# A change to a kernel

A Trainium2 kernel in Tile for eight cores. Each change is traced through the code before it is run; then its result is given, and at the end why.

## The inputs

From the reference program:

~~~python
D_MODEL = 1024
BATCH = 1
SEQ = 512
DEPTH = 1
CHUNK = 64
HEAD_DIM = 64
D_MIX = D_MODEL
N_MIXERS = 4
D_GROUP = D_MIX // N_MIXERS
POOL_WINDOWS = (2, 4, 8, 16)
POOL_GROUPS = len(POOL_WINDOWS)
POOL_CH = D_GROUP // POOL_GROUPS
B_HEADS = D_GROUP // HEAD_DIM
B_LEFT_CHUNKS = 8
B_BAND = (B_LEFT_CHUNKS + 1) * CHUNK
REL_CLIP = 128
C_HEADS = D_GROUP // HEAD_DIM
C_KV_HEADS = 2
C_GRP = C_HEADS // C_KV_HEADS
C_WINDOW = 128
C_WIN_CHUNKS = C_WINDOW // CHUNK
C_BAND = C_WIN_CHUNKS * CHUNK
SGU_GROUPS = 4
SGU_CH = D_GROUP // SGU_GROUPS
SGU_LEN = 128
IN_WIDTHS = (D_GROUP,
             D_GROUP, D_GROUP, D_GROUP,
             C_HEADS * HEAD_DIM, C_KV_HEADS * HEAD_DIM, C_KV_HEADS * HEAD_DIM,
             D_GROUP, D_GROUP)
D_IN = sum(IN_WIDTHS)
IN_SPLITS = [int(s) for s in np.cumsum(IN_WIDTHS)[:-1]]
PEER_HEADS = 8
N_KEYS = 128
N_EXPERTS = N_KEYS * N_KEYS
PEER_TOPK = 16
D_QUERY = 256
D_SUBKEY = D_QUERY // 2
PEER_BLOCK = 128
LN_EPS = 1e-5
NEG = -1e30
def setup_float32(seed: int = 0) -> dict:
    key = jax.random.key(0)
    ks = jax.random.split(key, 24)
    nrm = lambda k, shape, s: jax.random.normal(k, shape, jnp.float32) * s
    L = DEPTH
    return {
        "x": nrm(ks[0], (BATCH, SEQ, D_MODEL), 1.0),
        "ln_in_g": 1.0 + nrm(ks[1], (D_MODEL,), 0.02),
        "ln_in_b": nrm(ks[2], (D_MODEL,), 0.02),
        "w_in": nrm(ks[3], (L, D_MODEL, D_IN), D_MODEL ** -0.5),
        "w_out": nrm(ks[4], (L, D_MIX, D_MODEL), D_MIX ** -0.5 * BETA),
        "pool_lin": nrm(ks[5], (L, POOL_GROUPS, POOL_CH, POOL_CH), POOL_CH ** -0.5),
        "pool_scale": 1.0 + nrm(ks[6], (L, D_GROUP), 0.1),
        "rel_bias": nrm(ks[7], (L, B_HEADS, 2 * REL_CLIP + 1), 0.3),
        "sinks": nrm(ks[8], (L, C_HEADS), 0.5),
        "sgu_ln_g": 1.0 + nrm(ks[9], (L, D_GROUP), 0.02),
        "sgu_ln_b": nrm(ks[10], (L, D_GROUP), 0.02),
        "sgu_w": nrm(ks[11], (L, SGU_GROUPS, SGU_LEN, SGU_LEN), SGU_LEN ** -0.5),
        "sgu_b": 1.0 + nrm(ks[12], (L, SGU_GROUPS, SGU_LEN), 0.01),
        "ln1_g": 1.0 + nrm(ks[13], (L, D_MODEL), 0.02),
        "ln1_b": nrm(ks[14], (L, D_MODEL), 0.02),
        "peer_wq": nrm(ks[15], (L, D_MODEL, PEER_HEADS * D_QUERY), D_MODEL ** -0.5),
        "peer_keys": nrm(ks[16], (L, PEER_HEADS, 2, N_KEYS, D_SUBKEY), D_SUBKEY ** -0.5),
        "expert_u": nrm(ks[17], (L, N_EXPERTS, D_MODEL), D_MODEL ** -0.5),
        "expert_v": nrm(ks[18], (L, N_EXPERTS, D_MODEL), BETA),
        "ln2_g": 1.0 + nrm(ks[19], (L, D_MODEL), 0.02),
        "ln2_b": nrm(ks[20], (L, D_MODEL), 0.02),
    }
def setup_float32(seed=0):
    import zlib
    import numpy as np
    out = dict(_drawn_inputs(seed))
    spreads = {}
    factors = {'sinks': 19.925,
     'sgu_ln_g': 16.424,
     'sgu_ln_b': 10.895,
     'sgu_b': 15.246,
     'ln2_g': 22.858,
     'ln2_b': 23.714,
     'rel_bias': 2.915}
    for name, (base, spread) in spreads.items():
        noise = np.random.default_rng([zlib.crc32(name.encode()), seed]).standard_normal(out[name].shape)
        drawn = base * np.exp(spread * noise) if base else spread * noise
        out[name] = __import__('jax').numpy.asarray(drawn.astype(out[name].dtype))
    for name, factor in factors.items():
        out[name] = (out[name] * factor).astype(out[name].dtype)
    return out
def setup_inputs():
    return {k: jnp.asarray(v).astype(jnp.bfloat16) for k, v in setup_float32(0).items()}
~~~

## The kernel

This version passes the check below.

~~~python
import numpy as np
import ml_dtypes
from contextlib import ExitStack
from concourse import mybir, bass
BF = mybir.dt.bfloat16
F32 = mybir.dt.float32
I32 = mybir.dt.int32
AF = mybir.ActivationFunctionType
OP = mybir.AluOpType
AX = mybir.AxisListType
GR = [list(range(8))]
ALPHA = 2.0 ** 0.25
EPS = 1e-5
NEG = -1e30
ALLC = ("core_a", "core_b", "hbm")
RECTS = ((0, 2, 16), (2, 2, 5), (4, 4, 3), (8, 8, 1))
def input_shard_spec():
    return {
        "peer_wq": (None, None, ALLC),
        "peer_keys": (None, ALLC, None, None, None),
        "expert_u": (None, ALLC, None),
        "expert_v": (None, ALLC, None),
    }
def _tables():
    band = np.zeros((8, 128, 4, 64), np.float32)
    alibi = np.zeros((8, 2, 64, 2, 128), np.float32)
    maskb = np.zeros((8, 128, 512), np.float32)
    sgum = np.zeros((8, 128, 128), np.float32)
    i = np.arange(64)
    for c in range(8):
        for g, w in enumerate((2, 4, 8, 16)):
            for t in range(64):
                tg = 64 * c + t
                n = min(tg + 1, w)
                for s in range(128):
                    sg = 64 * c - 64 + s
                    if sg >= 0 and tg - n < sg <= tg:
                        band[c, s, g, t] += 1.0 / n
                band[c, 64 + t, g, t] -= 1.0
        p = np.arange(128)
        dist = np.abs(64 + i[:, None] - p[None, :]).astype(np.float32)
        for b in range(2):
            for g in range(2):
                h = 2 * b + g
                al = -(2.0 ** (-8.0 * (h + 1.0) / 4)) * dist
                if c == 0:
                    al = np.where(p[None, :] < 64, NEG, al)
                alibi[c, g, :, b, :] = al
        maskb[c, :, 64 * (c + 1):] = NEG
        par = c % 2
        for t in range(64):
            if par:
                sgum[c, t, :64 + t + 1] = 1.0
            else:
                sgum[c, t, 64:64 + t + 1] = 1.0
    tab = np.concatenate([band.reshape(8, 128, 256), alibi.reshape(8, 128, 256), maskb, sgum], axis=2)
    ident = np.eye(128, dtype=np.float32)
    sel = np.zeros((128, 176), np.float32)
    for r in range(8):
        for t in range(16):
            sel[16 * r + t, 112 + t] = 1.0
    const = np.concatenate([ident, sel], axis=1)
    bf = ml_dtypes.bfloat16
    return tab.reshape(1024, 1152).astype(bf), const.astype(bf)
def kernel(tc, ins, outs):
    nc = tc.nc
    with tc.manual_schedule():
        _body(tc, nc, ins, outs)
def _body(tc, nc, ins, outs):
    V, S, P, T, D = nc.vector, nc.scalar, nc.gpsimd, nc.tensor, nc.sync
    tab_np, const_np = _tables()
    tab_d = nc.inline_tensor(tab_np, name="ptab")
    const_d = nc.inline_tensor(const_np, name="pconst")
    ext_d = nc.dram_tensor("extbias", [4, 1024], BF)
    apid = S.partition_id()
    pid = D.partition_id()
    par = pid % 2
    with ExitStack() as es:
        sb = es.enter_context(tc.sbuf_pool(name="sb", bufs=1))
        psA = es.enter_context(tc.psum_pool(name="psA", bufs=4))
        psB = es.enter_context(tc.psum_pool(name="psB", bufs=2))
        def ps1(dt=F32):
            return psA.tile([128, 512] if dt == F32 else [128, 1024], dt, name="ps1", tag="ps1")
        def ps2():
            return psB.tile([128, 1024], F32, name="ps2", tag="ps2")
        def t_(name, shape, dt=BF):
            return sb.tile(shape, dt, name=name)
        epool = tc.sbuf_pool(name="early", bufs=1)
        ep = epool.__enter__()
        def e_(name, shape, dt=BF):
            return ep.tile(shape, dt, name=name)
        def gb_(name, i):
            return sb.tile([128, 1024], BF, name=name, tag="gb%d" % i)
        bigA = t_("bigA", [128, 16, 1024])
        bigB = t_("bigB", [128, 16, 1024])
        UT = t_("UT", [128, 8, 2048])
        wo = sb.tile([128, 8, 1024], BF, name="wo", tag="wo")
        wq = t_("wq", [128, 8, 256])
        w = bigA[:].rearrange("p a b -> p (a b)").rearrange("p (k c) -> p k c", k=8)
        U = bigB
        Vx = bigA
        HW = bigB[:].rearrange("p a b -> p (a b)")
        H = HW[:, 0:8192].rearrange("p (i t) -> p i t", i=16)
        W = HW[:, 8192:16384].rearrange("p (i t) -> p i t", i=16)
        wrm = e_("wrm", [128, 512])
        V.memset(wrm[:], 0.0)
        vecs = e_("vecs", [128, 128])
        P.memset(vecs[:], 0.0)
        mhalf = t_("mhalf", [128, 1], F32)
        P.memset(mhalf[:], -0.5)
        xs = e_("xs", [128, 1024])
        S.dma_start(out=xs[64:128, :], in_=ins["x"][0, bass.ds(apid * 64, 64), :])
        S.dma_start(out=xs[0:64, :], in_=ins["x"][0, bass.ds(((apid + 7) % 8) * 64, 64), :])
        for r, n in ((0, "ln_in_g"), (8, "ln_in_b")):
            S.dma_start(out=vecs[r:r + 8, :], in_=ins[n].rearrange("(k p) -> k p", p=128))
        for r, n in ((16, "ln1_g"), (24, "ln1_b")):
            S.dma_start(out=vecs[r:r + 8, :], in_=ins[n][0].rearrange("(k p) -> k p", p=128))
        S.dma_start(out=vecs[32:34, :], in_=ins["pool_scale"][0].rearrange("(k p) -> k p", p=128))
        ext = e_("ext", [4, 1024])
        D.dma_start(out=ext[:, 383:640], in_=ins["rel_bias"][0])
        const = t_("const", [128, 304])
        D.dma_start(out=const[:], in_=const_d[:, :])
        ident = const[:, 0:128]
        w_in_v = ins["w_in"][0].rearrange("(k p) c -> p k c", p=128)
        def load_w(c0, c1):
            for kh in range(2):
                D.dma_start(out=w[:, 4 * kh:4 * kh + 4, c0:c1], in_=w_in_v[:, 4 * kh:4 * kh + 4, c0:c1])
        load_w(512, 1024)
        tab = e_("tab", [128, 1152])
        D.dma_start(out=tab[:], in_=tab_d[bass.ds(pid * 128, 128), :])
        band = tab[:, 0:256]
        alibi = tab[:, 256:512]
        maskb = tab[:, 512:1024]
        sgum = tab[:, 1024:1152]
        slng = e_("slng", [128, 256])
        slnb = e_("slnb", [128, 256])
        D.dma_start(out=slng[:], in_=ins["sgu_ln_g"][0].partition_broadcast(128))
        D.dma_start(out=slnb[:], in_=ins["sgu_ln_b"][0].partition_broadcast(128))
        load_w(1536, 2048)
        P.tensor_copy(ext[:, 0:383], ext[:, 383:384].to_broadcast([4, 383]))
        P.tensor_copy(ext[:, 640:1024], ext[:, 639:640].to_broadcast([4, 384]))
        D.dma_start(out=ext_d[:, :], in_=ext[:])
        wsl = e_("wsl", [128, 4, 128])
        V.memset(wsl[:], 0.0)
        D.dma_start(out=wsl[0:64, :, 0:64],
                    in_=ins["sgu_w"][0, :, bass.ds(par * 64, 64), 0:64].rearrange("g t s -> t g s"))
        D.dma_start(out=wsl[0:64, :, 64:128],
                    in_=ins["sgu_w"][0, :, bass.ds(par * 64, 64), bass.ds(par * 64, 64)].rearrange("g t s -> t g s"))
        sgb = e_("sgb", [128, 4, 64])
        V.memset(sgb[:], 0.0)
        D.dma_start(out=sgb[0:1, :, :],
                    in_=bass.AP(tensor=ins["sgu_b"], offset=par * 64, ap=[[512, 1], [128, 4], [1, 64]]))
        load_w(0, 512)
        toep = e_("toep", [128, 2, 512])
        for e in range(2):
            src = bass.AP(tensor=ext_d, offset=pid * 64 + 1024 * e, ap=[[1, 64], [2048, 2], [1, 512]])
            D.dma_start(out=toep[64 * e:64 * e + 64, :, :], in_=src)
        load_w(1024, 1536)
        sinkb = t_("sinkb", [128, 2])
        for g in range(2):
            src = bass.AP(tensor=ins["sinks"], offset=g, ap=[[0, 64], [2, 2]])
            D.dma_start(out=sinkb[64 * g:64 * g + 64, :], in_=src, allow_slow_non_contiguous=True)
        lin = e_("lin", [128, 2, 128])
        V.memset(lin[:], 0.0)
        for e in range(2):
            D.dma_start(out=lin[64 * e:64 * e + 64, :, 64 * e:64 * e + 64],
                        in_=ins["pool_lin"][0, e::2].rearrange("g c d -> c g d"))
        wo_v = ins["w_out"][0].rearrange("(k p) c -> p k c", p=128)
        for k0, k1 in ((0, 2), (4, 6), (6, 8), (2, 4)):
            D.dma_start(out=wo[:, k0:k1, :], in_=wo_v[:, k0:k1, :])
        gin = gb_("gin", 0)
        bin_ = gb_("bin_", 1)
        D.dma_start(out=gin[:], in_=ins["ln_in_g"][:].partition_broadcast(128))
        D.dma_start(out=bin_[:], in_=ins["ln_in_b"][:].partition_broadcast(128))
        wq_v = ins["peer_wq"][0].rearrange("(k p) c -> p k c", p=128)
        keys = t_("keys", [128, 2, 128])
        u_v = ins["expert_u"][0].rearrange("(i j) d -> j i d", j=128)
        for i in range(4):
            D.dma_start(out=U[:, 2 * i:2 * i + 2, :], in_=u_v[:, 2 * i:2 * i + 2, :])
        D.dma_start(out=wq[:], in_=wq_v)
        D.dma_start(out=keys[:], in_=ins["peer_keys"][0, 0].rearrange("z n d -> n z d"))
        for i in range(4, 8):
            D.dma_start(out=U[:, 2 * i:2 * i + 2, :], in_=u_v[:, 2 * i:2 * i + 2, :])
        v_v = ins["expert_v"][0].rearrange("(i j) d -> j i d", j=128)
        yT = e_("yT", [128, 10, 128])
        V.memset(yT[:], 0.0)
        ydf = e_("ydf", [128, 2, 64], F32)
        bq = e_("bq", [128, 2, 128])
        V.memset(bq[:], 0.0)
        cq = e_("cq", [128, 2, 128])
        V.memset(cq[:], 0.0)
        ones = t_("ones", [128, 128])
        V.memset(ones[:], 1.0)
        L = t_("L", [128, 4, 128])
        V.memset(L[:], 0.0)
        identf = t_("identf", [128, 128], F32)
        V.tensor_copy(identf[:], ident)
        identa = t_("identa", [128, 128], F32)
        V.tensor_scalar(identa[:], ident, ALPHA, None, op0=OP.mult)
        for i in range(22):
            wp = ps1()
            T.matmul(wp[:], wrm[:, 0:128], wrm[:], start=True, stop=True)
        vps = ps1(BF)
        T.transpose(vps[:, 0:128], vecs[:], ident)
        vecT = t_("vecT", [128, 128], F32)
        V.tensor_copy(vecT[:], vps[:, 0:128])
        cnt = [0]
        def ln_mv(src, n, sep=None):
            cnt[0] += 1
            q = cnt[0]
            m = (n + 511) // 512
            st = t_("st%d" % q, [128, m, 6], F32)
            mv = t_("mv%d" % q, [128, 2], F32)
            rs = t_("rs%d" % q, [128, 1], F32)
            for j in range(m):
                V.bn_stats(st[:, j, :], src[:, j * 512:min(n, j * 512 + 512)])
            V.bn_aggr(mv[:], st[:])
            V.tensor_scalar(rs[:], mv[:, 1:2], EPS, None, op0=OP.add)
            P.tensor_tensor(rs[:], rs[:], mhalf[:], op=OP.pow)
            return mv, rs
        mv, rs = ln_mv(xs, 1024)
        xh = e_("xh", [128, 1024], F32)
        xT = e_("xT", [128, 8, 128])
        xTf = e_("xTf", [128, 8, 128], F32)
        tps = []
        V.tensor_scalar(xh[:], xs[:], mv[:, 0:1], rs[:], op0=OP.subtract, op1=OP.mult)
        for hf in range(2):
            tp = ps1()
            for k in range(4 * hf, 4 * hf + 4):
                T.transpose(tp[:, 128 * (k % 4):128 * (k % 4) + 128], xh[:, 128 * k:128 * k + 128], identf[:])
            tps.append(tp)
        for k in range(4):
            V.tensor_scalar(xT[:, k, :], tps[0][:, 128 * k:128 * k + 128], vecT[:, k:k + 1], vecT[:, 8 + k:9 + k], op0=OP.mult, op1=OP.add)
        for k in range(4, 8):
            S.activation(xT[:, k, :], tps[1][:, 128 * (k - 4):128 * (k - 4) + 128], AF.Identity, bias=vecT[:, 8 + k:9 + k], scale=vecT[:, k:k + 1])
        def nat(p, c0, c1, xx=(0,)):
            n = len(xx) * 8
            for j, x_ in enumerate(xx):
                for k in range(8):
                    T.matmul(p, (xTl if x_ else xT)[:, k, :], w[:, k, c0:c1], start=(j + k == 0), stop=(8 * j + k == n - 1))
        def tra(out, lh, rh):
            for k in range(8):
                T.matmul(out, lh(k), rh(k), start=(k == 0), stop=(k == 7))
        own = lambda k: xT[:, k, 64:128]
        pay1 = e_("pay1", [128, 384])
        kp = ps1()
        for b in range(2):
            tra(kp[:, 64 * b:64 * b + 64], lambda k: w[:, k, 512 + 128 * b:640 + 128 * b], own)
        vp = ps1()
        nat(vp[:, 0:256], 768, 1024)
        S.copy(pay1[:, 0:128], kp[:, 0:128])
        V.tensor_copy(pay1[:, 128:384], vp[:, 0:256])
        ag1 = e_("ag1", [128, 8, 384])
        with tc.collective(replica_groups=GR, shared_outs=[ag1[:]], sems=1) as cc:
            inc = cc.remote_dma_broadcast_einops(ag1[:], pay1[:], remote_sem=cc.sems[0], repeat="R p f -> S p R f")
            cc.wait_inc(cc.sems[0], inc, acquire=[ag1[:]])
        for k in range(4):
            V.tensor_scalar(xTf[:, k, :], tps[0][:, 128 * k:128 * k + 128], vecT[:, k:k + 1], vecT[:, 8 + k:9 + k], op0=OP.mult, op1=OP.add)
        for k in range(4, 8):
            S.activation(xTf[:, k, :], tps[1][:, 128 * (k - 4):128 * (k - 4) + 128], AF.Identity, bias=vecT[:, 8 + k:9 + k], scale=vecT[:, k:k + 1])
        xTl = e_("xTl", [128, 8, 128])
        V.tensor_tensor(xTl[:], xTf[:], xT[:], op=OP.subtract)
        dvp = ps1()
        nat(dvp[:, 0:256], 1792, 2048, (0, 1))
        dv = e_("dv", [128, 256], F32)
        S.activation(dv[:], dvp[:, 0:256], AF.Gelu)
        dup = ps1()
        for b in range(2):
            for j, xx in enumerate((xT, xTl)):
                for k in range(8):
                    T.matmul(dup[:, 64 * b:64 * b + 64], w[:, k, 1536 + 128 * b:1664 + 128 * b], xx[:, k, 64:128], start=(j + k == 0), stop=(j == 1 and k == 7))
        du = e_("du", [128, 2, 64], F32)
        S.activation(du[:].rearrange("p b t -> p (b t)"), dup[:, 0:128], AF.Gelu)
        mvs, rss = ln_mv(dv, 256)
        P.tensor_tensor(wsl[0:64], wsl[0:64], sgum[0:64].unsqueeze(1).to_broadcast([64, 4, 128]), op=OP.mult)
        wt_ps = ps1(BF)
        for g in range(4):
            T.transpose(wt_ps[:, 128 * g:128 * g + 128], wsl[:, g, :], ident)
        dvg = e_("dvg", [128, 256], F32)
        V.scalar_tensor_tensor(dvg[:], dv[:], mvs[:, 0:1], slng[:], op0=OP.subtract, op1=OP.mult)
        V.scalar_tensor_tensor(dvg[:], dvg[:], rss[:], slnb[:], op0=OP.mult, op1=OP.add)
        vn = e_("vn", [128, 256])
        vnl = e_("vnl", [128, 256])
        V.tensor_copy(vn[:], dvg[:])
        wT = e_("wT", [128, 4, 64])
        V.tensor_copy(wT[:], wt_ps[:, 0:512].rearrange("p (g t) -> p g t", g=4)[:, :, 0:64])
        V.tensor_tensor(vnl[:], dvg[:], vn[:], op=OP.subtract)
        biasm = e_("biasm", [128, 2, 512], F32)
        P.tensor_tensor(biasm[:], toep[:, :, ::-1], maskb.unsqueeze(1).to_broadcast([128, 2, 512]), op=OP.add)
        qp = ps1()
        for b in range(2):
            tra(qp[:, 64 * b:64 * b + 64], lambda k: w[:, k, 256 + 128 * b:384 + 128 * b], own)
        ap_ = ps1()
        nat(ap_[:, 0:256], 0, 256)
        for e in range(2):
            sl = slice(64 * e, 64 * e + 64)
            S.mul(bq[sl, :, sl], qp[sl, 0:128].rearrange("p (b t) -> p b t", b=2), 0.125)
        a_sb = e_("a_sb", [128, 256])
        S.copy(a_sb[:], ap_[:, 0:256])
        mx = ps1()
        for b in range(2):
            wr = wT[:, 2 * b:2 * b + 2, :].rearrange("p g t -> p (g t)")
            o = mx[:, 128 * b:128 * b + 128]
            T.matmul(o, vn[:, 128 * b:128 * b + 128], wr, start=True, stop=False)
            T.matmul(o, ones[:], sgb[:, 2 * b:2 * b + 2, :].rearrange("p g t -> p (g t)"), start=False, stop=False)
            T.matmul(o, vnl[:, 128 * b:128 * b + 128], wr, start=False, stop=True)
        def dsl(src, e):
            sl = slice(64 * e, 64 * e + 64)
            return src[sl, 0:256].rearrange("p (b t) -> p b t", b=2)[:, :, sl]
        for e in range(2):
            sl = slice(64 * e, 64 * e + 64)
            V.tensor_tensor(ydf[sl], du[sl], dsl(mx, e), op=OP.mult)
        V.tensor_copy(yT[:, 6:8, 64:128], ydf[:])
        V.tensor_tensor(yT[:, 8:10, 64:128], ydf[:], yT[:, 6:8, 64:128], op=OP.subtract)
        pp = ps1()
        for b in range(2):
            T.matmul(pp[:, 128 * b:128 * b + 128], a_sb[:, 128 * b:128 * b + 128], band[:, 128 * b:128 * b + 128], start=True, stop=True)
        pT = e_("pT", [128, 2, 64])
        for e in range(2):
            S.copy(pT[64 * e:64 * e + 64], dsl(pp, e))
        ya = ps1()
        for b in range(2):
            T.matmul(ya[:, 64 * b:64 * b + 64], lin[:, b, :], pT[:, b, :], start=True, stop=True)
        for b in range(2):
            S.activation(yT[:, b, 64:128], ya[:, 64 * b:64 * b + 64], AF.Copy, scale=vecT[:, 32 + b:33 + b])
        s_b = biasm
        P_b = e_("P_b", [128, 2, 512])
        mb = t_("mb", [128, 2], F32)
        sumb = t_("sumb", [128, 2], F32)
        nmb = t_("nmb", [128, 2], F32)
        def b_scores(b):
            sp_ = ps1()
            T.matmul(sp_[:], bq[:, b, :], ag1[:, :, 64 * b:64 * b + 64], start=True, stop=True)
            V.tensor_tensor_reduce(s_b[:, b, :], sp_[:], biasm[:, b, :], 1.0, -3e38, OP.add, OP.max, mb[:, b:b + 1])
            V.tensor_scalar(nmb[:, b:b + 1], mb[:, b:b + 1], -1.0, None, op0=OP.mult)
            S.activation(P_b[:, b, :], s_b[:, b, :], AF.Exp, bias=nmb[:, b:b + 1], accum_out=sumb[:, b:b + 1])
        cqp = ps1()
        for b in range(2):
            tra(cqp[:, 64 * b:64 * b + 64], lambda k: w[:, k, 1024 + 128 * b:1152 + 128 * b], own)
        for e in range(2):
            sl = slice(64 * e, 64 * e + 64)
            V.tensor_scalar(cq[sl, :, sl], cqp[sl, 0:128].rearrange("p (b t) -> p b t", b=2), 0.125, None, op0=OP.mult)
        wck = e_("wck", [128, 2, 8, 128])
        for b in range(2):
            P.tensor_copy(wck[:, b].rearrange("p k (r c) -> p k r c", r=2),
                          w[:, :, 1280 + 64 * b:1344 + 64 * b].unsqueeze(2).to_broadcast([128, 8, 2, 64]))
        cvp = ps1()
        nat(cvp[:, 0:128], 1408, 1536)
        ckp = ps1()
        for b in range(2):
            tra(ckp[:, 128 * b:128 * b + 128], lambda k: wck[:, b, k, :], lambda k: xT[:, k, :])
        ck = e_("ck", [128, 2, 128])
        S.copy(ck[:].rearrange("p b t -> p (b t)"), ckp[:, 0:256])
        cv2 = e_("cv2", [128, 2, 2, 64])
        V.tensor_copy(cv2[:], cvp[:, 0:128].rearrange("p (b d) -> p b d", b=2).unsqueeze(2).to_broadcast([128, 2, 2, 64]))
        sc_ps = ps1()
        for b in range(2):
            T.matmul(sc_ps[:, 128 * b:128 * b + 128], cq[:, b, :], ck[:, b, :], start=True, stop=True)
        s_c = e_("s_c", [128, 2, 128], F32)
        mc = t_("mc", [128, 2], F32)
        for b in range(2):
            V.tensor_tensor_reduce(s_c[:, b, :], sc_ps[:, 128 * b:128 * b + 128], alibi[:, 128 * b:128 * b + 128], 1.0, -3e38, OP.add, OP.max, mc[:, b:b + 1])
        dsk = t_("dsk", [128, 2], F32)
        V.tensor_tensor(mc[:], mc[:], sinkb[:], op=OP.max)
        V.tensor_tensor(dsk[:], sinkb[:], mc[:], op=OP.subtract)
        nmc = t_("nmc", [128, 2], F32)
        V.tensor_scalar(nmc[:], mc[:], -1.0, None, op0=OP.mult)
        Pc = e_("Pc", [128, 2, 128])
        sumc = t_("sumc", [128, 2], F32)
        for b in range(2):
            S.activation(Pc[:, b, :], s_c[:, b, :], AF.Exp, bias=nmc[:, b:b + 1], accum_out=sumc[:, b:b + 1])
        S.activation(dsk[:], dsk[:], AF.Exp)
        b_scores(0)
        b_scores(1)
        V.tensor_tensor(sumc[:], sumc[:], dsk[:], op=OP.add)
        V.reciprocal(sumc[:], sumc[:])
        for b in range(2):
            V.tensor_scalar(Pc[:, b, :], Pc[:, b, :], sumc[:, b:b + 1], None, op0=OP.mult)
        pct_ps = ps1(BF)
        for b in range(2):
            T.transpose(pct_ps[:, 128 * b:128 * b + 128], Pc[:, b, :], ident)
        PcT = e_("PcT", [128, 2, 128])
        S.copy(PcT[:].rearrange("p b t -> p (b t)"), pct_ps[:, 0:256])
        oc = ps1()
        for b in range(2):
            T.matmul(oc[:, 128 * b:128 * b + 128], cv2[:, b].rearrange("p r d -> p (r d)"), PcT[:, b, :], start=True, stop=True)
        def diag(blk, src, eng):
            for e in range(2):
                f = V.tensor_copy if eng == 0 else S.copy
                f(yT[64 * e:64 * e + 64, blk:blk + 2, 64:128], dsl(src, e))
        x0 = t_("x0", [128, 1024], F32)
        P.tensor_tensor(x0[:], xh[:], gin[:], op=OP.mult)
        P.tensor_tensor(x0[:], x0[:], bin_[:], op=OP.add)
        mix = ps2()
        def mixmm(ks, first=False, last=False):
            for hf in range(2):
                hs = slice(512 * hf, 512 * hf + 512)
                if first:
                    T.matmul(mix[:, hs], identa[:], x0[:, hs], start=True, stop=False)
                for k in ks:
                    T.matmul(mix[:, hs], yT[:, k, :], wo[:, k if k < 8 else k - 2, hs], start=False, stop=(last and k == ks[-1]))
        mixmm((0, 1, 6, 7, 8, 9), first=True)
        PbT = e_("PbT", [128, 2, 4, 128])
        for b in range(2):
            V.reciprocal(sumb[:, b:b + 1], sumb[:, b:b + 1])
            V.tensor_scalar(P_b[:, b, :], P_b[:, b, :], sumb[:, b:b + 1], None, op0=OP.mult)
            pt_ = ps1(BF)
            for t in range(4):
                T.transpose(pt_[:, 128 * t:128 * t + 128], P_b[:, b, 128 * t:128 * t + 128], ident)
            (S.copy if b else V.tensor_copy)(PbT[:, b].rearrange("p t q -> p (t q)"), pt_[:, 0:512])
        diag(4, oc, 1)
        mixmm((4, 5))
        ob = ps1()
        for b in range(2):
            for t in range(4):
                T.matmul(ob[:, 128 * b:128 * b + 128], ag1[:, 2 * t + 1, 128 + 128 * b:256 + 128 * b], PbT[:, b, t, :], start=(t == 0), stop=(t == 3))
        diag(2, ob, 0)
        mixmm((2, 3), last=True)
        mv1, rs1 = ln_mv(mix, 1024)
        nm1 = t_("nm1", [128, 1], F32)
        V.scalar_tensor_tensor(nm1[:], mv1[:, 0:1], -1.0, rs1[:], op0=OP.mult, op1=OP.mult)
        zh = xh
        V.tensor_scalar(zh[:, 0:512], mix[:, 0:512], mv1[:, 0:1], rs1[:], op0=OP.subtract, op1=OP.mult)
        S.activation(zh[:, 512:1024], mix[:, 512:1024], AF.Identity, bias=nm1[:], scale=rs1[:])
        x1o = t_("x1o", [128, 8, 64])
        zps = []
        for hf in range(2):
            zp = ps1()
            for k in range(4 * hf, 4 * hf + 4):
                T.transpose(zp[:, 128 * (k % 4):128 * (k % 4) + 128], zh[:, 128 * k:128 * k + 128], identf[:])
            zps.append(zp)
        for k in range(4):
            V.tensor_scalar(x1o[:, k, :], zps[0][:, 128 * k + 64:128 * k + 128], vecT[:, 16 + k:17 + k], vecT[:, 24 + k:25 + k], op0=OP.mult, op1=OP.add)
        for k in range(4, 8):
            S.activation(x1o[:, k, :], zps[1][:, 128 * (k - 4) + 64:128 * (k - 4) + 128], AF.Identity, bias=vecT[:, 24 + k:25 + k], scale=vecT[:, 16 + k:17 + k])
        g1 = gb_("g1", 0)
        b1 = gb_("b1", 1)
        D.dma_start(out=g1[:], in_=ins["ln1_g"][0].partition_broadcast(128))
        D.dma_start(out=b1[:], in_=ins["ln1_b"][0].partition_broadcast(128))
        for i in range(8):
            D.dma_start(out=Vx[:, 2 * i:2 * i + 2, :], in_=v_v[:, 2 * i:2 * i + 2, :])
        x1T = t_("x1T", [128, 8, 8, 64])
        with tc.collective(replica_groups=GR, shared_outs=[x1T[:]], sems=1) as cc:
            inc = cc.remote_dma_broadcast_einops(x1T[:], x1o[:], remote_sem=cc.sems[0], repeat="R p k t -> S p R k t")
            cc.wait_inc(cc.sems[0], inc, acquire=[x1T[:]])
        x1 = x0
        P.tensor_tensor(x1[:], zh[:], g1[:], op=OP.mult)
        P.tensor_tensor(x1[:], x1[:], b1[:], op=OP.add)
        epool.__exit__(None, None, None)
        post = es.enter_context(tc.sbuf_pool(name="post", bufs=1, reuse_waits="tile"))
        work = es.enter_context(tc.sbuf_pool(name="work", bufs=2, reuse_waits="tile"))
        def p_(name, shape, dt=BF):
            return post.tile(shape, dt, name=name)
        iotaJ = p_("iotaJ", [128, 128, 16])
        P.iota(iotaJ[:], pattern=[[1, 128], [0, 16]], base=0, channel_multiplier=0, allow_small_or_imprecise_dtypes=True)
        iotaR = p_("iotaR", [128, 128])
        P.iota(iotaR[:], pattern=[[1, 128]], base=0, channel_multiplier=0, allow_small_or_imprecise_dtypes=True)
        iotaI = p_("iotaI", [128, 128], I32)
        P.iota(iotaI[:], pattern=[[1, 128]], base=0, channel_multiplier=0)
        keysT = p_("keysT", [128, 2, 128], F32)
        kps = ps1(BF)
        for zz in range(2):
            T.transpose(kps[:, 128 * zz:128 * zz + 128], keys[:, zz, :], ident)
        S.copy(keysT[:].rearrange("p z n -> p (z n)"), kps[:, 0:256])
        for i in range(16):
            up = ps1(BF)
            for k in range(8):
                T.transpose(up[:, 128 * k:128 * k + 128], U[:, i, 128 * k:128 * k + 128], ident)
            dst = UT[:, :, 128 * i:128 * i + 128]
            (V.tensor_copy if i % 5 in (0, 2, 4) else S.copy)(dst, up[:].rearrange("p (k e) -> p k e", k=8))
        qT = post.tile([128, 2, 512], F32, name="qT", tag="qT")
        for zz in range(2):
            qps = ps1()
            for k in range(8):
                T.matmul(qps[:], wq[:, k, 128 * zz:128 * zz + 128], x1T[:, :, k, :], start=(k == 0), stop=(k == 7))
            if zz:
                V.tensor_copy(qT[:, zz, 0:256], qps[:, 0:256])
                S.copy(qT[:, zz, 256:512], qps[:, 256:512])
            else:
                V.tensor_copy(qT[:, zz, :], qps[:])
        sps = ps2()
        for zz in range(2):
            for tt in range(4):
                o = 512 * zz + 128 * tt
                T.matmul(sps[:, o:o + 128], qT[:, zz, 128 * tt:128 * tt + 128], keysT[:, zz, :], start=True, stop=True)
        def u_block(i):
            hp = ps1()
            for k in range(8):
                T.matmul(hp[:], UT[:, k, 128 * i:128 * i + 128], x1T[:, :, k, :], start=(k == 0), stop=(k == 7))
            S.activation(H[:, i, :], hp[:], AF.Gelu)
        sc = p_("sc", [128, 8, 128], I32)
        top = p_("top", [128, 8, 16], F32)
        tmp = p_("tmp", [128, 2, 128], F32)
        for zz in range(2):
            V.scalar_tensor_tensor(sc[:, 4 * zz:4 * zz + 4, :], sps[:, 512 * zz:512 * zz + 512].bitcast(I32).rearrange("p (a n) -> p a n", a=4), -128,
                                   iotaI[:].unsqueeze(1).to_broadcast([128, 4, 128]), op0=OP.bitwise_and, op1=OP.bitwise_or)
            for a in range(4 * zz, 4 * zz + 4, 2):
                for j in range(2):
                    V.max(top[:, a + j, 0:8], sc[:, a + j, :].bitcast(F32))
                for j in range(2):
                    V.match_replace(tmp[:, j, :], top[:, a + j, 0:8], sc[:, a + j, :].bitcast(F32), -3e38)
                for j in range(2):
                    V.max(top[:, a + j, 8:16], tmp[:, j, :])
        topi = top[:].bitcast(I32)
        ti = p_("ti", [128, 8, 16], I32)
        V.tensor_scalar(ti[:, 0:4, :], topi[:, 0:4, :], 127, 7, op0=OP.bitwise_and, op1=OP.logical_shift_left)
        V.tensor_scalar(ti[:, 4:8, :], topi[:, 4:8, :], 127, None, op0=OP.bitwise_and)
        mx1 = p_("mx1", [128, 8], F32)
        V.tensor_scalar(mx1[:], top[:, :, 0], 0.03125, None, op0=OP.add)
        td = p_("td", [128, 8, 16], F32)
        V.tensor_tensor(td[:], top[:], mx1[:].unsqueeze(2).to_broadcast([128, 8, 16]), op=OP.subtract)
        cand = p_("cand", [128, 4, 62], F32)
        cidx = p_("cidx", [128, 4, 62], I32)
        o = 0
        for a0, na, nb in RECTS:
            sh = [128, 4, na, nb]
            for dst, s_, op_ in ((cand, td, OP.add), (cidx, ti, OP.bitwise_or)):
                V.tensor_tensor(dst[:, :, o:o + na * nb].rearrange("p t (a b) -> p t a b", a=na),
                                s_[:, 0:4, a0:a0 + na].unsqueeze(3).to_broadcast(sh),
                                s_[:, 4:8, 0:nb].unsqueeze(2).to_broadcast(sh), op=op_)
            o += na * nb
        key = p_("key", [128, 4, 62], I32)
        V.scalar_tensor_tensor(key[:], cand[:].bitcast(I32), -16384, cidx[:], op0=OP.bitwise_and, op1=OP.bitwise_or)
        kk = p_("kk", [128, 4, 16], F32)
        tm2 = p_("tm2", [128, 4, 62], F32)
        for t in range(4):
            V.max(kk[:, t, 0:8], key[:, t, :].bitcast(F32))
        for t in range(4):
            V.match_replace(tm2[:, t, :], kk[:, t, 0:8], key[:, t, :].bitcast(F32), -3e38)
        for t in range(4):
            V.max(kk[:, t, 8:16], tm2[:, t, :])
        kki = kk[:].bitcast(I32)
        ij = p_("ij", [128, 2, 4, 16], I32)
        kc = p_("kc", [128, 4, 16], I32)
        V.tensor_scalar(kc[:], kki, -16384, None, op0=OP.bitwise_and)
        th = p_("th", [128, 4, 16], F32)
        for i in range(7):
            u_block(i)
        S.activation(th[:], kc[:].bitcast(F32), AF.Tanh, scale=0.5)
        V.tensor_scalar(ij[:, 0], kki, 7, 127, op0=OP.logical_shift_right, op1=OP.bitwise_and)
        V.tensor_scalar(ij[:, 1], kki, 127, None, op0=OP.bitwise_and)
        V.tensor_copy(L[:, :, 0:32].rearrange("p t (q k) -> p q t k", q=2), ij[:])
        ge = p_("ge", [128, 4, 16], F32)
        dn = p_("dn", [128, 4, 16], F32)
        V.tensor_scalar(dn[:], th[:], -1.0, 1.0, op0=OP.mult, op1=OP.add)
        V.reciprocal(dn[:], dn[:])
        V.scalar_tensor_tensor(ge[:], th[:], 1.0, dn[:], op0=OP.add, op1=OP.mult)
        gs = p_("gs", [128, 4], F32)
        V.tensor_reduce(gs[:], ge[:], axis=AX.X, op=OP.add)
        V.reciprocal(gs[:], gs[:])
        V.tensor_tensor(L[:, :, 32:48], ge[:], gs[:].unsqueeze(2).to_broadcast([128, 4, 16]), op=OP.mult)
        lp = ps1(BF)
        for t in range(4):
            T.transpose(lp[:, 128 * t:128 * t + 128], L[:, t, :], ident)
        pay3 = p_("pay3", [64, 512])
        V.tensor_copy(pay3[:], lp[0:64, 0:512])
        Lr = t_("Lr", [128, 3, 64])
        with tc.collective(replica_groups=GR, shared_outs=[Lr[:]], sems=1) as cc:
            inc = 0
            for q in range(3):
                inc += cc.remote_dma_broadcast_einops(Lr[:, q, :], pay3[16 * q:16 * q + 16, :], remote_sem=cc.sems[0],
                                                      rearrange="R k (S t) -> S (R k) t")
            cc.wait_inc(cc.sems[0], inc, acquire=[Lr[:]])
        Hp = H.rearrange("p i (r q t) -> p i r q t", r=8, q=4)
        Wp = W.rearrange("p i (q r t) -> p i q r t", q=4, r=8)
        LrF = p_("LrF", [128, 2, 64], F32)
        V.tensor_copy(LrF[:], Lr[:, 0::2, :])
        Grs = [post.tile([128, 8, 16, 16], BF, name="Gr%d" % p) for p in range(4)]
        ui = [7]
        def u_upto(n):
            while ui[0] < n:
                u_block(ui[0])
                ui[0] += 1
        with tc.collective(replica_groups=GR, shared_outs=[g_[:] for g_ in Grs], sems=4) as cc:
            incs = []
            for p in range(4):
                Bp = work.tile([128, 128, 16], BF, name="Bp")
                Ap = work.tile([128, 16, 128], BF, name="Ap")
                V.tensor_tensor(Bp[:], iotaJ[:], Lr[:, 1, 16 * p:16 * p + 16].unsqueeze(1).to_broadcast([128, 128, 16]), op=OP.is_equal)
                for t in range(16):
                    tt = 16 * p + t
                    V.tensor_scalar(Ap[:, t, :], iotaR[:], LrF[:, 0, tt:tt + 1], LrF[:, 1, tt:tt + 1], op0=OP.is_equal, op1=OP.mult)
                u_upto((10, 12, 14, 15)[p])
                Gs = work.tile([128, 8, 16, 16], BF, name="Gs")
                for hf in range(2):
                    gp = ps2()
                    for t in range(8):
                        T.matmul(gp[:, 128 * t:128 * t + 128], Bp[:, :, 8 * hf + t], Ap[:, 8 * hf + t, :], start=True, stop=True)
                    S.copy(Gs[:].rearrange("p s i t -> p (s i) t")[:, :, 8 * hf:8 * hf + 8].rearrange("p c t -> p t c"),
                           gp[:].rearrange("p (t c) -> p t c", t=8))
                incs.append(cc.remote_dma_broadcast_einops(Grs[p][:], Gs[:], remote_sem=cc.sems[p], rearrange="R p S i t -> S p R i t"))
            u_upto(16)
            for p in range(4):
                cc.wait_inc(cc.sems[p], incs[p], acquire=[Grs[p][:]])
        g2 = gb_("g2", 0)
        b2 = gb_("b2", 1)
        D.dma_start(out=g2[:], in_=ins["ln2_g"][0].partition_broadcast(128))
        D.dma_start(out=b2[:], in_=ins["ln2_b"][0].partition_broadcast(128))
        def wmul(p):
            for i in range(16):
                V.tensor_tensor(Wp[:, i, p], Grs[p][:, :, i, :], Hp[:, i, :, p, :], op=OP.mult)
        yrs = [UT[:, p, 0:1024] for p in range(4)]
        wmul(0)
        with tc.collective(replica_groups=GR, shared_outs=yrs, sems=4) as cc:
            incs = []
            for p in range(4):
                y = ps2()
                for i in range(16):
                    for hf in range(2):
                        T.matmul(y[:, 512 * hf:512 * hf + 512], W[:, i, 128 * p:128 * p + 128], Vx[:, i, 512 * hf:512 * hf + 512], start=(i == 0), stop=(i == 15))
                if p < 3:
                    wmul(p + 1)
                ysb = work.tile([128, 1024], BF, name="ysb")
                S.copy(ysb[:, 0:512], y[:, 0:512])
                V.tensor_copy(ysb[:, 512:1024], y[:, 512:1024])
                incs.append(cc.remote_dma_broadcast_einops(yrs[p], ysb[:], remote_sem=cc.sems[p], rearrange="R (S t) d -> S (R t) d"))
            for p in range(4):
                cc.wait_inc(cc.sems[p], incs[p], acquire=[yrs[p]])
        fin = ps2()
        for hf in range(2):
            hs = slice(512 * hf, 512 * hf + 512)
            T.matmul(fin[:, hs], identa[:], x1[:, hs], start=True, stop=False)
            for p in range(4):
                T.matmul(fin[:, hs], const[:, 176 - 16 * p:304 - 16 * p], yrs[p][:, hs], start=False, stop=(p == 3))
        z2 = post.tile([128, 1024], F32, name="z2", tag="qT")
        mv2, rs2 = ln_mv(fin, 1024)
        o = UT[:, 4, 0:1024]
        og = sb.tile([128, 8, 1024], BF, name="og", tag="wo")[0:64]
        nm2 = t_("nm2", [128, 1], F32)
        V.scalar_tensor_tensor(nm2[:], mv2[:, 0:1], -1.0, rs2[:], op0=OP.mult, op1=OP.mult)
        for hf in range(2):
            hs = slice(512 * hf, 512 * hf + 512)
            S.activation(z2[:, hs], fin[:, hs], AF.Identity, bias=nm2[:], scale=rs2[:])
            V.tensor_tensor(z2[:, hs], z2[:, hs], g2[:, hs], op=OP.mult)
            V.tensor_tensor(o[:, hs], z2[:, hs], b2[:, hs], op=OP.add)
        with tc.collective(replica_groups=GR, shared_outs=[og], sems=1) as cc:
            inc = cc.remote_dma_broadcast_einops(og, o[64:128, :], remote_sem=cc.sems[0], repeat="R p f -> S p R f")
            cc.wait_inc(cc.sems[0], inc, acquire=[og])
        D.dma_start(out=outs[0][0].rearrange("(r t) d -> t r d", r=8), in_=og)
~~~

## The check

Each version is built for the chip and then run in the instruction-level simulator with its race detector on. The run must end, and the outputs must be finite and agree with the reference within bounds. A version can fail by a data race, a semaphore race, a deadlock, NaN or inf, wrong values, a read of memory that it has not written, or a refusal by the build. The simulator fills memory that was never written with NaN and refuses most reads of bytes that still belong to an earlier tile. Tile gives a tile its slot at its first write; tiles of one tag take their slots in the order in which the code first writes them, while other ready work may be reordered; a deadlock over slots is found when the kernel is built.

## Change 1, to the kernel above

~~~diff
--- before.py
+++ after.py
@@ -72,9 +72,6 @@
     tab_d = nc.inline_tensor(tab_np, name="ptab")
     const_d = nc.inline_tensor(const_np, name="pconst")
     ext_d = nc.dram_tensor("extbias", [4, 1024], BF)
-    apid = S.partition_id()
-    pid = D.partition_id()
-    par = pid % 2
     with ExitStack() as es:
         sb = es.enter_context(tc.sbuf_pool(name="sb", bufs=1))
         psA = es.enter_context(tc.psum_pool(name="psA", bufs=4))
@@ -108,7 +105,20 @@
         P.memset(vecs[:], 0.0)
         mhalf = t_("mhalf", [128, 1], F32)
         P.memset(mhalf[:], -0.5)
+        const = t_("const", [128, 304])
+        D.dma_start(out=const[:], in_=const_d[:, :])
+        ident = const[:, 0:128]
+        w_in_v = ins["w_in"][0].rearrange("(k p) c -> p k c", p=128)
+        def load_w(c0, c1, khs=(0, 1)):
+            for kh in khs:
+                D.dma_start(out=w[:, 4 * kh:4 * kh + 4, c0:c1], in_=w_in_v[:, 4 * kh:4 * kh + 4, c0:c1])
+        load_w(512, 1024, (0,))
+        apid = S.partition_id()
+        pid = D.partition_id()
+        par = pid % 2
         xs = e_("xs", [128, 1024])
+        ext = e_("ext", [4, 1024])
+        S.dma_start(out=ext[:, 383:640], in_=ins["rel_bias"][0])
         S.dma_start(out=xs[64:128, :], in_=ins["x"][0, bass.ds(apid * 64, 64), :])
         S.dma_start(out=xs[0:64, :], in_=ins["x"][0, bass.ds(((apid + 7) % 8) * 64, 64), :])
         for r, n in ((0, "ln_in_g"), (8, "ln_in_b")):
@@ -116,41 +126,32 @@
         for r, n in ((16, "ln1_g"), (24, "ln1_b")):
             S.dma_start(out=vecs[r:r + 8, :], in_=ins[n][0].rearrange("(k p) -> k p", p=128))
         S.dma_start(out=vecs[32:34, :], in_=ins["pool_scale"][0].rearrange("(k p) -> k p", p=128))
-        ext = e_("ext", [4, 1024])
-        D.dma_start(out=ext[:, 383:640], in_=ins["rel_bias"][0])
-        const = t_("const", [128, 304])
-        D.dma_start(out=const[:], in_=const_d[:, :])
-        ident = const[:, 0:128]
-        w_in_v = ins["w_in"][0].rearrange("(k p) c -> p k c", p=128)
-        def load_w(c0, c1):
-            for kh in range(2):
-                D.dma_start(out=w[:, 4 * kh:4 * kh + 4, c0:c1], in_=w_in_v[:, 4 * kh:4 * kh + 4, c0:c1])
-        load_w(512, 1024)
+        load_w(512, 1024, (1,))
+        wsl = e_("wsl", [128, 4, 128])
+        V.memset(wsl[:], 0.0)
+        D.dma_start(out=wsl[0:64, :, 0:64],
+                    in_=ins["sgu_w"][0, :, bass.ds(par * 64, 64), 0:64].rearrange("g t s -> t g s"))
+        D.dma_start(out=wsl[0:64, :, 64:128],
+                    in_=ins["sgu_w"][0, :, bass.ds(par * 64, 64), bass.ds(par * 64, 64)].rearrange("g t s -> t g s"))
         tab = e_("tab", [128, 1152])
         D.dma_start(out=tab[:], in_=tab_d[bass.ds(pid * 128, 128), :])
         band = tab[:, 0:256]
         alibi = tab[:, 256:512]
         maskb = tab[:, 512:1024]
         sgum = tab[:, 1024:1152]
+        load_w(1536, 2048)
+        P.tensor_copy(ext[:, 0:383], ext[:, 383:384].to_broadcast([4, 383]))
+        P.tensor_copy(ext[:, 640:1024], ext[:, 639:640].to_broadcast([4, 384]))
+        D.dma_start(out=ext_d[:, :], in_=ext[:])
         slng = e_("slng", [128, 256])
         slnb = e_("slnb", [128, 256])
         D.dma_start(out=slng[:], in_=ins["sgu_ln_g"][0].partition_broadcast(128))
         D.dma_start(out=slnb[:], in_=ins["sgu_ln_b"][0].partition_broadcast(128))
-        load_w(1536, 2048)
-        P.tensor_copy(ext[:, 0:383], ext[:, 383:384].to_broadcast([4, 383]))
-        P.tensor_copy(ext[:, 640:1024], ext[:, 639:640].to_broadcast([4, 384]))
-        D.dma_start(out=ext_d[:, :], in_=ext[:])
-        wsl = e_("wsl", [128, 4, 128])
-        V.memset(wsl[:], 0.0)
-        D.dma_start(out=wsl[0:64, :, 0:64],
-                    in_=ins["sgu_w"][0, :, bass.ds(par * 64, 64), 0:64].rearrange("g t s -> t g s"))
-        D.dma_start(out=wsl[0:64, :, 64:128],
-                    in_=ins["sgu_w"][0, :, bass.ds(par * 64, 64), bass.ds(par * 64, 64)].rearrange("g t s -> t g s"))
+        load_w(0, 512)
         sgb = e_("sgb", [128, 4, 64])
         V.memset(sgb[:], 0.0)
         D.dma_start(out=sgb[0:1, :, :],
                     in_=bass.AP(tensor=ins["sgu_b"], offset=par * 64, ap=[[512, 1], [128, 4], [1, 64]]))
-        load_w(0, 512)
         toep = e_("toep", [128, 2, 512])
         for e in range(2):
             src = bass.AP(tensor=ext_d, offset=pid * 64 + 1024 * e, ap=[[1, 64], [2048, 2], [1, 512]])
@@ -166,22 +167,13 @@
             D.dma_start(out=lin[64 * e:64 * e + 64, :, 64 * e:64 * e + 64],
                         in_=ins["pool_lin"][0, e::2].rearrange("g c d -> c g d"))
         wo_v = ins["w_out"][0].rearrange("(k p) c -> p k c", p=128)
-        for k0, k1 in ((0, 2), (4, 6), (6, 8), (2, 4)):
-            D.dma_start(out=wo[:, k0:k1, :], in_=wo_v[:, k0:k1, :])
-        gin = gb_("gin", 0)
-        bin_ = gb_("bin_", 1)
-        D.dma_start(out=gin[:], in_=ins["ln_in_g"][:].partition_broadcast(128))
-        D.dma_start(out=bin_[:], in_=ins["ln_in_b"][:].partition_broadcast(128))
         wq_v = ins["peer_wq"][0].rearrange("(k p) c -> p k c", p=128)
         keys = t_("keys", [128, 2, 128])
         u_v = ins["expert_u"][0].rearrange("(i j) d -> j i d", j=128)
-        for i in range(4):
-            D.dma_start(out=U[:, 2 * i:2 * i + 2, :], in_=u_v[:, 2 * i:2 * i + 2, :])
-        D.dma_start(out=wq[:], in_=wq_v)
-        D.dma_start(out=keys[:], in_=ins["peer_keys"][0, 0].rearrange("z n d -> n z d"))
-        for i in range(4, 8):
-            D.dma_start(out=U[:, 2 * i:2 * i + 2, :], in_=u_v[:, 2 * i:2 * i + 2, :])
         v_v = ins["expert_v"][0].rearrange("(i j) d -> j i d", j=128)
+        def load_u(i0, i1):
+            for i in range(i0, i1):
+                D.dma_start(out=U[:, 2 * i:2 * i + 2, :], in_=u_v[:, 2 * i:2 * i + 2, :])
         yT = e_("yT", [128, 10, 128])
         V.memset(yT[:], 0.0)
         ydf = e_("ydf", [128, 2, 64], F32)
@@ -200,10 +192,6 @@
         for i in range(22):
             wp = ps1()
             T.matmul(wp[:], wrm[:, 0:128], wrm[:], start=True, stop=True)
-        vps = ps1(BF)
-        T.transpose(vps[:, 0:128], vecs[:], ident)
-        vecT = t_("vecT", [128, 128], F32)
-        V.tensor_copy(vecT[:], vps[:, 0:128])
         cnt = [0]
         def ln_mv(src, n, sep=None):
             cnt[0] += 1
@@ -215,8 +203,7 @@
             for j in range(m):
                 V.bn_stats(st[:, j, :], src[:, j * 512:min(n, j * 512 + 512)])
             V.bn_aggr(mv[:], st[:])
-            V.tensor_scalar(rs[:], mv[:, 1:2], EPS, None, op0=OP.add)
-            P.tensor_tensor(rs[:], rs[:], mhalf[:], op=OP.pow)
+            P.tensor_scalar(rs[:], mv[:, 1:2], EPS, -0.5, op0=OP.add, op1=OP.pow)
             return mv, rs
         mv, rs = ln_mv(xs, 1024)
         xh = e_("xh", [128, 1024], F32)
@@ -224,6 +211,10 @@
         xTf = e_("xTf", [128, 8, 128], F32)
         tps = []
         V.tensor_scalar(xh[:], xs[:], mv[:, 0:1], rs[:], op0=OP.subtract, op1=OP.mult)
+        vps = ps1(BF)
+        T.transpose(vps[:, 0:128], vecs[:], ident)
+        vecT = t_("vecT", [128, 128], F32)
+        V.tensor_copy(vecT[:], vps[:, 0:128])
         for hf in range(2):
             tp = ps1()
             for k in range(4 * hf, 4 * hf + 4):
@@ -253,13 +244,18 @@
         ag1 = e_("ag1", [128, 8, 384])
         with tc.collective(replica_groups=GR, shared_outs=[ag1[:]], sems=1) as cc:
             inc = cc.remote_dma_broadcast_einops(ag1[:], pay1[:], remote_sem=cc.sems[0], repeat="R p f -> S p R f")
+            P.memset(wo[0:1, :, 0:1], 0.0)
             cc.wait_inc(cc.sems[0], inc, acquire=[ag1[:]])
-        for k in range(4):
-            V.tensor_scalar(xTf[:, k, :], tps[0][:, 128 * k:128 * k + 128], vecT[:, k:k + 1], vecT[:, 8 + k:9 + k], op0=OP.mult, op1=OP.add)
-        for k in range(4, 8):
-            S.activation(xTf[:, k, :], tps[1][:, 128 * (k - 4):128 * (k - 4) + 128], AF.Identity, bias=vecT[:, 8 + k:9 + k], scale=vecT[:, k:k + 1])
+        for k0, k1 in ((0, 2), (6, 8), (4, 6), (2, 4)):
+            D.dma_start(out=wo[:, k0:k1, :], in_=wo_v[:, k0:k1, :])
+        D.dma_start(out=keys[:], in_=ins["peer_keys"][0, 0].rearrange("z n d -> n z d"))
+        D.dma_start(out=wq[:], in_=wq_v)
+        load_u(0, 4)
+        for k in range(8):
+            S.activation(xTf[:, k, :], tps[k // 4][:, 128 * (k % 4):128 * (k % 4) + 128], AF.Identity, bias=vecT[:, 8 + k:9 + k], scale=vecT[:, k:k + 1])
         xTl = e_("xTl", [128, 8, 128])
-        V.tensor_tensor(xTl[:], xTf[:], xT[:], op=OP.subtract)
+        V.tensor_tensor(xTl[:, 0:4], xTf[:, 0:4], xT[:, 0:4], op=OP.subtract)
+        V.tensor_tensor(xTl[:, 4:8], xTf[:, 4:8], xT[:, 4:8], op=OP.subtract)
         dvp = ps1()
         nat(dvp[:, 0:256], 1792, 2048, (0, 1))
         dv = e_("dv", [128, 256], F32)
@@ -340,15 +336,12 @@
         for e in range(2):
             sl = slice(64 * e, 64 * e + 64)
             V.tensor_scalar(cq[sl, :, sl], cqp[sl, 0:128].rearrange("p (b t) -> p b t", b=2), 0.125, None, op0=OP.mult)
-        wck = e_("wck", [128, 2, 8, 128])
-        for b in range(2):
-            P.tensor_copy(wck[:, b].rearrange("p k (r c) -> p k r c", r=2),
-                          w[:, :, 1280 + 64 * b:1344 + 64 * b].unsqueeze(2).to_broadcast([128, 8, 2, 64]))
         cvp = ps1()
         nat(cvp[:, 0:128], 1408, 1536)
         ckp = ps1()
         for b in range(2):
-            tra(ckp[:, 128 * b:128 * b + 128], lambda k: wck[:, b, k, :], lambda k: xT[:, k, :])
+            for e in range(2):
+                tra(ckp[64 * e:64 * e + 64, 128 * b:128 * b + 128], lambda k: w[:, k, 1280 + 64 * b:1344 + 64 * b], lambda k: xT[:, k, :])
         ck = e_("ck", [128, 2, 128])
         S.copy(ck[:].rearrange("p b t -> p (b t)"), ckp[:, 0:256])
         cv2 = e_("cv2", [128, 2, 2, 64])
@@ -388,15 +381,13 @@
             for e in range(2):
                 f = V.tensor_copy if eng == 0 else S.copy
                 f(yT[64 * e:64 * e + 64, blk:blk + 2, 64:128], dsl(src, e))
-        x0 = t_("x0", [128, 1024], F32)
-        P.tensor_tensor(x0[:], xh[:], gin[:], op=OP.mult)
-        P.tensor_tensor(x0[:], x0[:], bin_[:], op=OP.add)
         mix = ps2()
         def mixmm(ks, first=False, last=False):
             for hf in range(2):
                 hs = slice(512 * hf, 512 * hf + 512)
                 if first:
-                    T.matmul(mix[:, hs], identa[:], x0[:, hs], start=True, stop=False)
+                    for k in range(4 * hf, 4 * hf + 4):
+                        T.matmul(mix[:, 128 * k:128 * k + 128], xTf[:, k, :], identa[:], start=True, stop=False)
                 for k in ks:
                     T.matmul(mix[:, hs], yT[:, k, :], wo[:, k if k < 8 else k - 2, hs], start=False, stop=(last and k == ks[-1]))
         mixmm((0, 1, 6, 7, 8, 9), first=True)
@@ -433,17 +424,19 @@
             V.tensor_scalar(x1o[:, k, :], zps[0][:, 128 * k + 64:128 * k + 128], vecT[:, 16 + k:17 + k], vecT[:, 24 + k:25 + k], op0=OP.mult, op1=OP.add)
         for k in range(4, 8):
             S.activation(x1o[:, k, :], zps[1][:, 128 * (k - 4) + 64:128 * (k - 4) + 128], AF.Identity, bias=vecT[:, 24 + k:25 + k], scale=vecT[:, 16 + k:17 + k])
+        x1T = t_("x1T", [128, 8, 8, 64])
+        with tc.collective(replica_groups=GR, shared_outs=[x1T[:]], sems=1) as cc:
+            inc = cc.remote_dma_broadcast_einops(x1T[:], x1o[:], remote_sem=cc.sems[0], repeat="R p k t -> S p R k t")
+            P.memset(U[0:1, 8:16, 0:1], 0.0)
+            cc.wait_inc(cc.sems[0], inc, acquire=[x1T[:]])
+        load_u(4, 8)
         g1 = gb_("g1", 0)
         b1 = gb_("b1", 1)
         D.dma_start(out=g1[:], in_=ins["ln1_g"][0].partition_broadcast(128))
         D.dma_start(out=b1[:], in_=ins["ln1_b"][0].partition_broadcast(128))
         for i in range(8):
             D.dma_start(out=Vx[:, 2 * i:2 * i + 2, :], in_=v_v[:, 2 * i:2 * i + 2, :])
-        x1T = t_("x1T", [128, 8, 8, 64])
-        with tc.collective(replica_groups=GR, shared_outs=[x1T[:]], sems=1) as cc:
-            inc = cc.remote_dma_broadcast_einops(x1T[:], x1o[:], remote_sem=cc.sems[0], repeat="R p k t -> S p R k t")
-            cc.wait_inc(cc.sems[0], inc, acquire=[x1T[:]])
-        x1 = x0
+        x1 = t_("x1", [128, 1024], F32)
         P.tensor_tensor(x1[:], zh[:], g1[:], op=OP.mult)
         P.tensor_tensor(x1[:], x1[:], b1[:], op=OP.add)
         epool.__exit__(None, None, None)
~~~

### Trace

1. Diff in order.
 - Start: `apid`, `pid`, `par` move below the first weight load. `const`, `ident` and `load_w(512, 1024, (0,))` move up; `load_w` gains `khs`. `ext` loads on the ACT queue.
 - Loads: `load_w(512, 1024, (1,))`; `wsl` and `tab` come earlier, `slng`/`slnb` later. `gin`, `bin_` are dropped. `wo`, `keys`, `wq`, `U` loads are deferred through `load_u`.
 - `vecT` is made after `xh`.
 - `ln_mv`: one `P.tensor_scalar` with add, then pow.
 - First collective: adds `P.memset(wo[0:1, :, 0:1], 0.0)`; the `wo`, `keys`, `wq` and U 0-7 loads follow it.
 - `xTf` entirely on ScalarE; `xTl` in two halves.
 - `wck` is removed; `ckp` is written in 64-partition halves.
 - `x0` is removed; the residual enters `mix` through four 128-column matmuls per half.
 - `x1T` collective moves up with `P.memset(U[0:1, 8:16, 0:1], 0.0)`; `load_u(4, 8)` after it; `x1` is a new tile.

2. Is every moved name defined before use? `ident` is set before `identf`, `identa` and the transposes. `pid` and `par` precede the `wsl`, `tab`, `sgb` and `toep` loads. `apid` precedes the `xs` loads. `khs=(0,)` fills k 0-3 and `(1,)` fills k 4-7 of columns 512-1023, so `kp` and `vp` read written bytes. `ext[:, 383:640]` is loaded before `P.tensor_copy(ext[:, 0:383], ...)`; Tile tracks that dependency across queues. Names and bytes are covered.

3. Does the `vecT` move upset the `ps1` ring of four? After 22 `wp` tiles come `vps`, `tp0`, `tp1`, `kp`, `vp`, `dvp`. `vp` takes the slot of `vps`, freed by `V.tensor_copy(vecT[:], vps[:, 0:128])`. `dvp` takes the slot of `kp`, whose only reader, `S.copy(pay1[:, 0:128], kp[:, 0:128])`, is written before `nat(dvp[:, 0:256], ...)`. `dup` follows the last reads of `vp`, `tp0` and `tp1`, which are all written before it. No cycle arises.

4. `P.tensor_scalar(rs[:], mv[:, 1:2], EPS, -0.5, op0=OP.add, op1=OP.pow)`: are the operands legal? `mv` and `rs` are SBUF tiles, so GpSimd touches no PSUM, even where `src` is `mix`. The scalars are immediates. It computes (var+eps)^-0.5, the same value as the two old instructions. The Trainium skill does not list pow for this form; the printed code already uses `OP.pow` on GpSimd, and no printed line shows a refusal.

5. Do the memsets race with the DMAs? `P.memset(wo[0:1, :, 0:1], 0.0)` writes one element in each of eight rows. Each later `wo[:, k0:k1, :]` DMA overlaps it, giving a tracked write-after-write, and the four ranges (0,2), (6,8), (4,6), (2,4) cover k 0-7, so no zero remains. U rows 8-15 are memset, then `load_u(4, 8)` writes rows 8-15 in full. `load_u(0, 4)` writes rows 0-7. The transposes of `U[:, i, ...]` come after both. `Vx` shares `bigA` with `w`; its loads stay after all reads of `w` and keep the tracked dependency.

6. `ckp` without `wck`: `tra(ckp[64 * e:64 * e + 64, 128 * b:128 * b + 128], ...)` has lhsT [128, 64] and rhs [128, 128], so output is [64, 128] at partition 0 or 64. Those are legal column-tile starts. Each of the four groups runs k=0..7 to the end before the next starts. The start of (b=0, e=1) clears bits only in quadrants 2-3; the start of (b=1, e=0) clears quadrants 0-1, where (b=0, e=0) is finished and its data remain. Both halves hold the same 64 key channels, as `wck` gave. Values agree.

7. The new residual in shape: `T.matmul(mix[:, 128 * k:128 * k + 128], xTf[:, k, :], identa[:], start=True, stop=False)`. lhsT is [d, token], rhs is ALPHA·I, so the output is ALPHA·x[token, 128k+d']. `xTf` already has the gain and bias, so it equals the former `identa` times `x0`. Both operands are fp32. Shape and value are right for each matmul taken alone.

8. Do the four starts harm each other? `mix` is [128, 1024] fp32: columns 0-511 form one 2 KiB bank, 512-1023 the next. The Trainium skill's page on PSUM says a first matmul clears the written bits of the whole 2 KiB bank in the quadrants it writes, whichever columns it covers, leaving data in place. M is 128, so all four quadrants are touched. By hand for hf=0:
 - k=0: bits cleared, columns 0-127 written and set.
 - k=1: the whole bank cleared, columns 128-255 set; 0-127 clear.
 - k=2: only 256-383 set.
 - k=3: only 384-511 set.

9. Next on the in-order matmul stream is yT block 0: `T.matmul(mix[:, hs], yT[:, k, :], wo[...], start=False, ...)` over all 512 columns. Where bits are clear, a matmul without the start flag overwrites. Columns 0-383 therefore lose ALPHA·x and take the first product; 384-511 add. Blocks 1, 6, 7, 8, 9 and later 4, 5, 2, 3 find bits set and add onto that. For hf=1 the bank is the second one, k=4..7, and columns 512-895 lose the residual while 896-1023 keep it. The old single 512-wide start set every bit in its bank. Could something restore the residual? After `first=True`, no line writes it to `mix` again.

10. Effect: six of eight 128-column blocks reach `ln_mv(mix, 1024)` without the unit-scale ALPHA·x. Then `zh`, `x1o`, the routing and `x1` all change. The numbers stay finite: `xTf` is fully written, `yT` is zeroed or filled, and the variance is positive. Is the sharing of a bank also seen elsewhere, as in `tp`? Those transposes never accumulate after the last start, so they are unharmed.

11. Remaining: `x1 = t_("x1", ...)` replaces `x0` at equal size and is written from `zh`, `g1`, `b1` before `epool` closes. Dropping `wck` frees 4 KiB per partition. The `gb0`/`gb1` tags now start with `g1`, `b1`, so there is no earlier reader to wait on.

12. Ranking: the cleared bits in `mix` are certain on every schedule, because the TensorE matmuls complete in program order. No ordering, space or deadlock fault was found ahead of it; the pow instruction is only a small doubt about the build. The run should end with finite outputs far from the reference, because the residual is missing from three quarters of the columns.

Verdict before the run: it gives wrong values (chance of passing: 4 in 100).

### Result

The version was refused by the build.

~~~text
AssertionError: tensor_scalar on nc.gpsimd: op0=add and op1=pow must each be one of bypass, add, subtract, mult, max, min, is_equal, is_gt, is_ge, is_le, is_lt, the Pool engine's TENSOR_SCALAR op set (neuron-cc: NCC_IXCG966 "Instruction engine check failed (Pool)"; a bit-vector op pair is a Vector-engine-only form there, NCC_IBIR766). not_equal and the bit-vector ops run on nc.vector.tensor_scalar; divide, pow, mod and abs_max on neither engine's tensor_scalar
~~~

## Trying a fix

The message refuses a `tensor_scalar` on `nc.gpsimd` with `op0=add` and `op1=pow`: pow is outside the Pool set it lists, and it bars pow from the Vector engine's `tensor_scalar` too. Change 1 made that instruction in `ln_mv` from two. Step 4 had only doubted it; the older `OP.pow` was a `tensor_tensor` with `mhalf`. A repair can keep pow there, with the Vector add and Pool `tensor_tensor` returning; no other printed `tensor_scalar` takes pow. A second fault was hidden behind the refusal: steps 8 and 9, which hold, show four starts per bank in `mixmm` dropping the residual from 768 of 1024 columns. One start over all 512 columns must come first; yT block 0 can give it, with the four residual matmuls accumulating afterwards.

~~~diff
--- before.py
+++ after.py
@@ -204,5 +204,6 @@
                 V.bn_stats(st[:, j, :], src[:, j * 512:min(n, j * 512 + 512)])
             V.bn_aggr(mv[:], st[:])
-            P.tensor_scalar(rs[:], mv[:, 1:2], EPS, -0.5, op0=OP.add, op1=OP.pow)
+            V.tensor_scalar(rs[:], mv[:, 1:2], EPS, None, op0=OP.add)
+            P.tensor_tensor(rs[:], rs[:], mhalf[:], op=OP.pow)
             return mv, rs
         mv, rs = ln_mv(xs, 1024)
@@ -386,9 +387,9 @@
             for hf in range(2):
                 hs = slice(512 * hf, 512 * hf + 512)
+                for k in ks:
+                    T.matmul(mix[:, hs], yT[:, k, :], wo[:, k if k < 8 else k - 2, hs], start=(first and k == ks[0]), stop=(last and k == ks[-1]))
                 if first:
                     for k in range(4 * hf, 4 * hf + 4):
-                        T.matmul(mix[:, 128 * k:128 * k + 128], xTf[:, k, :], identa[:], start=True, stop=False)
-                for k in ks:
-                    T.matmul(mix[:, hs], yT[:, k, :], wo[:, k if k < 8 else k - 2, hs], start=False, stop=(last and k == ks[-1]))
+                        T.matmul(mix[:, 128 * k:128 * k + 128], xTf[:, k, :], identa[:], start=False, stop=False)
         mixmm((0, 1, 6, 7, 8, 9), first=True)
         PbT = e_("PbT", [128, 2, 4, 128])
~~~

The pow form is the one the passing kernel used, so the build should accept it. In each bank of `mix` the yT block 0 matmul sets the bits of all 512 columns, and every later product, the residual included, adds. No tile or slot is added. The remaining risk is a third fault hidden by the refusal, in the 64-partition `ckp` groups, the deferred loads or the memsets; the trace found none there, so a pass is likelier than not. Chance of passing: 80 in 100.

The patched version passed the check.

The run confirms that the patched version builds and agrees with the reference; it was not run on a chip. The patch cures the refusal and gives up the fused instruction; the add could also stay on `nc.gpsimd`. No run tested the `mixmm` hunk alone, so its need is not proven. "One start over all 512 columns must come first" is false: a start on only the first 128-column matmul of each bank would do.

## Why change 1 failed

What decides is the build's op set for `tensor_scalar`, checked per instruction and per engine; pow is outside it. Before the change `P.tensor_tensor` with the tile `mhalf` did the pow, and `tensor_scalar` did only the add.

In `mix` the deciding rule is in the PSUM page of the Trainium skill: a start clears the written bits of its whole bank in the quadrants it writes, not only of its columns. A single 512-wide start per bank protected the residual before.

On a chip. The build refuses this version, so no program exists and nothing reaches a chip.

The trace in hindsight. Step 4 went wrong. It visited the right line, then let it through because "the printed code already uses `OP.pow` on GpSimd". That use is `P.tensor_tensor(rs[:], rs[:], mhalf[:], op=OP.pow)`, a different instruction, and op support was assumed to carry over. The old code offered a hint: it kept a whole tile, `mhalf`, filled with -0.5 only to give pow a tensor operand, although an immediate would have been simpler. Step 12 then ranked this doubt below the PSUM fault, though a build refusal is met before any value exists.

Steps 8 to 10 argue a second fault, and their count of six lost blocks out of eight holds on recount. The failing version never ran, so those wrong values were not observed. Step 1 misreads two moves, without effect on the verdict: `tab` now loads after the two `wsl` loads, not earlier than before, and only the U loads go through `load_u`; those of `wo`, `keys` and `wq` are plain `D.dma_start` calls.

To carry over. When a change fuses two instructions into one `tensor_scalar`, check each ALU op against what that instruction accepts on that engine; the same op in `tensor_tensor` on the engine is no evidence.
